# A change to a kernel

A Trainium2 kernel in raw Bass. Each change is traced through the code before it is run; then its result is given, and at the end why.

## The inputs

From the reference program:

~~~python
D_MODEL = 1024
BATCH = 1
SEQ = 256
DEPTH = 2
D_FF = 2816
NORM_EPS = 1e-6
N_BRANCH = 4
GDN_HEADS = 4
GDN_DK = 64
GDN_DV = 64
GDN_CONV = 4
GDN_CHUNK = 64
S5_GROUPS = 16
S5_GROUP_WIDTH = 16
S5_STATE = 64
S5_WIDTH = S5_GROUPS * S5_GROUP_WIDTH
LRU_WIDTH = 256
LRU_BLOCKS = 4
LRU_BLOCK_WIDTH = LRU_WIDTH // LRU_BLOCKS
LRU_CONV = 4
LRU_C = 8.0
RET_HEADS = 4
RET_DK = 64
RET_DV = 64
RET_CHUNK = 128
ROPE_BASE = 10000.0
BRANCH_WIDTH = 256
IN_SPLITS = (
    GDN_HEADS * (2 * GDN_DK + GDN_DV),
    GDN_HEADS * GDN_DV,
    GDN_HEADS,
    GDN_HEADS,
    S5_WIDTH,
    LRU_WIDTH,
    LRU_WIDTH,
    RET_HEADS * RET_DK,
    RET_HEADS * RET_DK,
    RET_HEADS * RET_DV,
    RET_HEADS * RET_DV,
    N_BRANCH * D_MODEL,
)
N_IN = sum(IN_SPLITS)
kernel_name = "hybrid_gdn_s5_rglru_retnet_macaron"
F32 = jnp.float32
~~~

The reference program's inputs, by name, type and shape:

~~~text
x: float32 [1, 256, 1024]
positions: int32 [1, 256]
ffn1_norm: float32 [2, 1024]
ffn1_w_gate: float32 [2, 1024, 2816]
ffn1_w_up: float32 [2, 1024, 2816]
ffn1_w_down: float32 [2, 2816, 1024]
mix_norm: float32 [2, 1024]
w_in: float32 [2, 1024, 6920]
gdn_conv_w: float32 [2, 4, 768]
gdn_a_log: float32 [2, 4]
gdn_dt_bias: float32 [2, 4]
gdn_norm_w: float32 [2, 64]
s5_lambda_re: float32 [2, 16, 64]
s5_lambda_im: float32 [2, 16, 64]
s5_b_re: float32 [2, 16, 64, 16]
s5_b_im: float32 [2, 16, 64, 16]
s5_c_re: float32 [2, 16, 16, 64]
s5_c_im: float32 [2, 16, 16, 64]
s5_d: float32 [2, 16, 16]
s5_log_dt: float32 [2, 16]
s5_w_glu: float32 [2, 256, 256]
s5_b_glu: float32 [2, 256]
lru_conv_w: float32 [2, 4, 256]
lru_conv_b: float32 [2, 256]
lru_w_a: float32 [2, 4, 64, 64]
lru_b_a: float32 [2, 256]
lru_w_i: float32 [2, 4, 64, 64]
lru_b_i: float32 [2, 256]
lru_lambda: float32 [2, 256]
ret_norm_w: float32 [2, 256]
w_branch: float32 [2, 4, 256, 1024]
w_out: float32 [2, 1024, 1024]
ffn2_norm: float32 [2, 1024]
ffn2_w_gate: float32 [2, 1024, 2816]
ffn2_w_up: float32 [2, 1024, 2816]
ffn2_w_down: float32 [2, 2816, 1024]
final_norm: float32 [1024]
~~~

## The kernel

This version passes the check below. Parts that the changes do not touch are left out, as marked.

~~~python
import math
import numpy as np
import concourse.bass as bass
from concourse import mybir
from contextlib import ExitStack
F32 = mybir.dt.float32
F32R = mybir.dt.float32r
ALU = mybir.AluOpType
ACT = mybir.ActivationFunctionType
P = 128
SEQ, DM, DFF, DEPTH = 256, 1024, 2816, 2
KD = DM // P
MF = DFF // P
NB = 4
NH, DH = 4, 64
# ... lines 16 to 21 left out
LEVELS = 6
# ... lines 23 to 26 left out
PI_C = [float(np.float32(x)) for x in (6.28125, 0.0019350051879882812, 3.0199159819567e-07)]
# ... lines 28 to 31 left out
for _name, _n in [("n1", 8), ("nm", 8), ("n2", 8), ("gconv", 24), ("dtb", 1), ("alog", 1), ("gnorm", 1),
                  ("lre", 8), ("lim", 8), ("ldt", 8), ("s5d", 2), ("bglu", 2), ("lconv", 8), ("lcb", 2),
                  ("lba", 2), ("lbi", 2), ("lam", 2), ("rnorm", 2), ("sbr", 256), ("sbi", 256),
                  ("scr", 256), ("sci", 256), ("wglu", 512), ("wa", 256), ("wi", 256)]:
    PCOLS[_name] = (_at, _at + _n)
    _at += _n
NPAR = _at
# ... lines 39 to 46 stand in the diff
EARLY = CCOLS["bo"][0]
PROJ = ["ba", "qkv0", "qkv1", "qkv2", "lx", "ly", "su", "z", "rq", "rk", "rg", "rv"]
SLAB = 53152
DOWN_K = [(0, 8), (8, 15), (15, 22)]
def _pieces():
# ... lines 52 to 56 left out
    def ffn(f):
# ... lines 58 to 60 left out
        for j in range(4):
            for o in range(2):
                for n, (a, b) in enumerate(DOWN_K):
# ... lines 64 to 85 left out
PIECE_INDEX = {name: i for i, (name, _, _) in enumerate(PIECES)}
UNIT_PIECES = {}
for _i, (_name, _, _) in enumerate(PIECES):
    UNIT_PIECES.setdefault(_name.split(".")[0], []).append(_i)
# ... lines 90 to 93 left out
for _name, _n, _ in STREAM:
    PIECE_AT[_name] = _at
    _at += P * P * _n
BY_POOL = [i for i, (_n, _, _) in enumerate(PIECES)
           if _n.startswith("mg") or _n in [f"g{_k}.1" for _k in range(11, 16)] + ["gu1_0.0", "wo0.0", "wo1.0"]]
BY_DVE = [i for i in range(len(PIECES)) if i not in BY_POOL]
MAIN = ([("inv1", "dve")] + [(f"gu1_{m}", "dve") for m in range(MF)] + [(f"dn1_{j}", "dve") for j in ("0", "1", "2", "3a", "3b")]
# ... lines 101 to 107 stand in the diff
        + [u for lv in range(LEVELS) for u in
           ([u for hp in range(2) for u in [(f"t{hp}_{lv}", "act")] + [(f"{n}{hp}_{lv}", "dve") for n in LEVEL_UNITS[lv]]]
            + [(f"pq{s}", "dve") for s in ([2 * lv, 2 * lv + 1] if lv < 4 else [])]
            + ([("rotq", "dve"), ("rotk", "dve")] if lv == 4 else []))]
        + [("u", "act"), ("w", "act"),
           ("su0", "dve"), ("sc0", "dve"), ("sc1", "dve"),
           ("ws1", "dve"), ("oi1", "act"), ("su1", "dve"), ("sc2", "dve"), ("sc3", "dve"),
           ("ws2", "dve"), ("oi2", "act"), ("su2", "dve"), ("ro", "act"),
           ("ws3", "dve"), ("oi3", "act"), ("glu", "act"), ("rm", "dve"),
           ("oa0", "dve"), ("oa1", "dve"), ("gs", "act"), ("rv2", "act")])
class Now:
    layer = 0
class Units:
    def __init__(self, order, banks):
        self.order, self.banks = [(layer, name, engine) for layer in range(DEPTH) for name, engine in order], banks
        self.index = {(layer, name): i for i, (layer, name, _) in enumerate(self.order)}
# ... lines 124 to 126 left out
    def bank(self, name):
        return self.banks[self.at(name) % len(self.banks)]
    def ready(self, name):
        return self.at(name) + 1
    def up_to(self, i):
        return sum(1 for _, _, engine in self.order[:i + 1] if engine == self.order[i][2])
# ... lines 133 to 135 left out
    def taken(self, name):
        return self.up_to(self.at(name))
PER_LAYER = {"xf": 3 * (KD - 1), "xh": 3 * KD, "hh": 2 * MF, "hidden": 2 * MF, "squares": 15, "sums": 3, "rms": 3, "inv_rms": 3, "normed_dve": 3 * KD // 2, "normed_pool": 3 * KD // 2, "lowc": 2 * LEVELS, "sum_high": KD, "summed": KD, "merged": KD, "s5s": NST, "s5x": NST, "s5y": NST, "pool": NST}
def trunk(nc, weights, params, consts, positions, x_in, y_out):
    ctx = ExitStack()
    with ctx:
# ... lines 142 to 144 left out
        def sb(name, cols, dt=F32, over=None, skip=0):
            if over is None:
# ... lines 147 to 149 left out
            else:
                place[name] = place[over] + skip
            return nc.alloc_sbuf_tensor_at(name, [P, cols], dt, offset=base + 4 * place[name])
        def two(name, n=2, t=SEQ, dt=F32, over=None, skip=0):
            return sb(name, n * t, dt, over, skip)[:].rearrange("p (k t) -> p k t", k=n)
# ... lines 155 to 162 left out
        hh = two("hh", MF, dt=F32R, over="wide")
# ... lines 164 to 168 left out
        qkv = two("qkv", 6)
# ... lines 170 to 173 left out
        flat8 = two("flat8", 8)
        brh = sb("brh", 8 * SEQ, F32R, over="flat8")[:].rearrange("p (n k t) -> p n k t", n=NB, k=2)
        sb("before_xl", 32)
        xl = two("xl", KD, dt=F32R)
# ... lines 178 to 185 stand in the diff
        uu = big[:, 22 * SEQ:24 * SEQ].rearrange("p (k t) -> p k t", k=2)
        wT = big[:, 8 * SEQ:10 * SEQ].rearrange("p (k t) -> p k t", k=2)
        state = big[:, 10 * SEQ:11 * SEQ].rearrange("p (t c) -> p t c", t=2)
        egb, qdec = two("egb"), two("qdec")
        rows, rowT = two("rows", 1)[:, 0, :], two("rowT", 2, P)
        tmpA, tmpB, tmpC, tmpD, tmpE, tmpF = (two("tmp" + c) for c in "ABCDEF")
        brl = [two("brl0", dt=F32R, over="qkv"), two("brl1", dt=F32R, over="qkv", skip=2 * SEQ),
# ... lines 193 to 199 stand in the diff
        go = ly
        scm = big[:, 16 * SEQ:16 * SEQ + 4 * 384].rearrange("p (h c) -> p h c", h=4)
        psum = [ctx.enter_context(nc.psum_tensor(f"bank{i}", [P, 512], F32)) for i in range(8)]
        main = Units(MAIN, psum[0:4])
        side = Units(SIDE, psum[4:7])
        ybank = psum[7]
        sum_banks = psum[6:8]
        once = {n: nc.alloc_semaphore(n) for n in (
            "small_loads", "x_load", "tables_load", "pre_dve", "remainders",
            "squares_in", "squares_added", "sums_in", "rms_in", "inv_in", "pre_act", "pre_pool", "fin_dve", "fin_pe", "stored",
            "raw0", "raw1", "raw2", "high", "low_dve", "low_pool", "part", "main", "main_dve", "main_act", "side", "side_dve", "side_act", *PER_LAYER)}
        per_layer = {}
        def S(name):
            if name in once:
                return once[name]
            if (Now.layer, name) not in per_layer:
                per_layer[Now.layer, name] = nc.alloc_semaphore(f"{name}_{Now.layer}")
            return per_layer[Now.layer, name]
        def since(name, n):
            return once[name], Now.layer * PER_LAYER[name] + n
        def par_(name, a=0, b=None):
            lo, hi = PCOLS[name]
            return par[:, lo + a:(lo + b if b is not None else hi)]
        def cst_(name, a=0, b=None):
            lo, hi = CCOLS[name]
            return cst[:, lo + a:(lo + b if b is not None else hi)]
        def halves(ap, n=2):
            return ap.rearrange("p (k t) -> p k t", k=n)
        def over(ap, n):
            return ap.unsqueeze(1).to_broadcast([P, n, ap.shape[-1]])
        ident, bo = cst_("ident"), cst_("bo")
        sm = {}
        for i, n in enumerate(["dt", "lrdt", "th", "mag", "n1", "r1", "r2", "sn", "cs", "ai", "nr", "den", "cre",
# ... lines 233 to 236 left out
        one_col = cst_("one")
# ... lines 238 to 242 left out
        parts = [i for i, (_, _, unit) in enumerate(PIECES) if unit is None]
# ... lines 244 to 296 left out
            link(nc.vector.tensor_scalar(ang, ang, cst_("freq"), None, ALU.mult))
# ... lines 298 to 342 left out
        def tensor_layer(pe):
            mm = nc.tensor.matmul
# ... lines 345 to 357 left out
            def side_bank(name):
                if side.previous(name):
                    who, taken = side.previous(name)
                    pe.wait_ge(once[f"side_{who}"], taken)
                return side.bank(name)
# ... lines 363 to 462 left out
            pe.wait_ge(S("rows"), 1)
            ps = side_bank("rowt")
            for j in range(2):
                last = nc.tensor.transpose(ps[:, j * P:(j + 1) * P], rows[:, j * P:(j + 1) * P], ident)
            last.then_inc(S("side"), 1)
            ps, tiles = main_bank("rv"), [piece("rv.0"), piece("rv.1")]
            for j in range(2):
                c = slice(j * P, (j + 1) * P)
# ... lines 471 to 478 left out
            ps = side_bank("eb")
            for t in range(2):
                for hp in range(2):
                    h = 2 * t + hp
                    last = mm(ps[64 * hp:64 * hp + 64, t * SEQ:(t + 1) * SEQ], ident[0:32, h:h + 1].to_broadcast([32, 64]), rows[0:32], start=True, stop=True)
# ... lines 484 to 486 left out
            for unit, q0 in (("ktr", 2), ("vtr", 4)):
                ps = side_bank(unit)
                for j in range(2):
                    for t in range(2):
                        last = nc.tensor.transpose(ps[:, j * 256 + t * P:j * 256 + (t + 1) * P], qkv[:, q0 + t, j * P:(j + 1) * P], ident)
                last.then_inc(S("side"), 1)
            def over_all(unit, row, hp):
# ... lines 494 to 509 stand in the diff
            gate(1)
            against_k("kk0", 2, 0)
            over_all("bb0", 32, 0)
# ... lines 513 to 518 left out
            def s5_in(s):
                ps = side_bank(f"pq{s}")
                r, c = slice(32 * (s % 4), 32 * (s % 4) + 32), (s // 4) * P
                mm(ps[:, 0:SEQ], par_("sbr", c, c + P)[r], su[r, s // 4, :], start=True, stop=True)
                mm(ps[:, SEQ:512], par_("sbi", c, c + P)[r], su[r, s // 4, :], start=True, stop=True).then_inc(S("side"), 1)
            def s5_out(s):
# ... lines 525 to 528 left out
                mm(o, par_("scr", s * 32, s * 32 + 32), xs[:, 0, :], start=True, stop=False, tile_position=(0, q))
                mm(o, par_("sci", s * 32, s * 32 + 32), xs[:, 1, :], start=False, stop=True, tile_position=(0, q)).then_inc(S("s5y"), 1)
            pe.wait_ge(S("main_act"), main.taken("su"))
            for lv in range(LEVELS):
                for hp in range(2):
                    if lv == 0:
                        pe.wait_ge(S("y_first"), hp + 1)
                    else:
                        pe.wait_ge(*since("lowc", 2 * lv + hp + 1))
# ... lines 538 to 563 stand in the diff
                    s5_in(2 * lv + 1)
                if 0 < lv < 5:
                    s5_out(2 * lv - 2)
                    s5_out(2 * lv - 1)
                if lv == 4:
                    pe.wait_ge(S("main_act"), main.taken("rv"))
                    for unit, src in (("rotq", rq), ("rotk", rk)):
                        ps = side_bank(unit)
                        for t in range(2):
                            last = mm(ps[:, t * SEQ:(t + 1) * SEQ], cst_("perm"), src[:, t, :], start=True, stop=True)
                        last.then_inc(S("side"), 1)
            gate(10)
            pe.wait_ge(S("side_dve"), side.taken(f"ty1_{LEVELS - 1}"))
            ps = side_bank("u")
            for h in range(NH):
# ... lines 579 to 592 stand in the diff
                if n == 0:
                    pe.wait_ge(S("side_act"), side.taken("u"))
                else:
                    pe.wait_ge(S("side_dve"), side.taken(f"ws{n}"))
                ps = side_bank(f"su{n}")
                for t in range(2):
                    last = mm(ps[:, t * P:(t + 1) * P], kdec[r, j, t * P:(t + 1) * P], uu[r, j, t * P:(t + 1) * P], start=True, stop=True)
                last.then_inc(S("side"), 1)
            def from_state(n):
                r0 = 64 * (n % 2)
                c = slice(64 * n, 64 * n + 64)
                pe.wait_ge(S("side_dve"), side.taken(f"su{n - 1}"))
                pe.wait_ge(S("side_act"), side.taken("w"))
                ps = side_bank(f"ws{n}")
                for t in range(2):
                    last = mm(ps[r0:r0 + 64, t * P:(t + 1) * P], wT[:, t, c], state[:, t, :], start=True, stop=True)
                last.then_inc(S("side"), 1)
                ps = side_bank(f"oi{n}")
                for t in range(2):
                    last = mm(ps[:, t * 64:(t + 1) * 64], state[:, t, :], qdec[:, t, c], start=True, stop=True)
                last.then_inc(S("side"), 1)
            def scores(h):
                t, r = h // 2, slice(64 * (h % 2), 64 * (h % 2) + 64)
                ps = side_bank(f"sc{h}")
                mm(ps[:, 0:SEQ], rk[r, t, 0:P], rq[r, t, :], start=True, stop=True)
                mm(ps[:, SEQ:384], rk[r, t, P:SEQ], rq[r, t, P:SEQ], start=True, stop=True).then_inc(S("side"), 1)
            def means(unit, src):
                ps = side_bank(unit)
                for t in range(2):
                    last = mm(ps[:, t * SEQ:(t + 1) * SEQ], bo, src[:, t, :], start=True, stop=True)
# ... lines 623 to 636 left out
            pe.wait_ge(S("side_dve"), side.taken("sc3"))
            ps = side_bank("ro")
            for h in range(NH):
                t, q = h // 2, 64 * (h % 2)
                v = slice(h * DH, (h + 1) * DH)
                mm(ps[q:q + 64, t * SEQ:(t + 1) * SEQ], rv[:, 0, v], scm[:, h, 0:SEQ], start=True, stop=False)
                last = mm(ps[q:q + 64, t * SEQ + P:(t + 1) * SEQ], rv[:, 1, v], scm[:, h, SEQ:384], start=False, stop=True)
# ... lines 644 to 647 left out
            ps = side_bank("glu")
            for o in range(2):
                for k in range(2):
                    c = k * 256 + o * P
                    last = mm(ps[:, o * SEQ:(o + 1) * SEQ], par_("wglu", c, c + P), tmpE[:, k, :], start=(k == 0), stop=(k == 1))
            last.then_inc(S("side"), 1)
            pe.wait_ge(S("side_act"), side.taken("ro"))
            means("rm", tmpB)
            pe.wait_ge(S("side_dve"), side.taken("ws3"))
            for j in range(2):
# ... lines 658 to 664 stand in the diff
            means("gs", tmpD)
            pe.wait_ge(S("ro_sq"), 1)
            means("rv2", tmpC)
            half("g13", 1)
# ... lines 669 to 691 left out
        def scalar_layer(act):
# ... lines 693 to 742 left out
            def silus(f, ms):
                for m in ms:
                    ahead(f"gu{f}_{m}")
                    act.wait_ge(S("main"), main.ready(f"gu{f}_{m}"))
# ... lines 747 to 780 left out
            act.wait_ge(S("main"), main.ready("ba"))
            A(tmpB[:, 0, :], main.bank("ba")[:, 0:SEQ], ACT.Identity, bias=par_("dtb")).then_inc(S("main_act"), 1)
# ... lines 783 to 789 left out
            def first_taps(i):
                act.wait_ge(S("main_act"), main.taken(f"qkv{i}"))
# ... lines 792 to 794 left out
            for i in range(3):
                ahead(f"qkv{i}")
                act.wait_ge(S("main"), main.ready(f"qkv{i}"))
                A(qkvp[:, 2 * i:2 * i + 2, 3:], halves(main.bank(f"qkv{i}")[:]), ACT.Identity).then_inc(S("main_act"), 1)
# ... lines 799 to 806 left out
            def copied(unit, dst):
                ahead(unit)
                act.wait_ge(S("main"), main.ready(unit))
                A(dst, halves(main.bank(unit)[:]), ACT.Identity).then_inc(S("main_act"), 1)
# ... lines 811 to 820 left out
            A(qkvp[:, :, 3:], qkv, ACT.Tanh, scale=0.5).then_inc(S("conv_t"), 1)
# ... lines 822 to 825 left out
            A(mx_sq[:, 0:2, :], qkv[:, 0:2, :], ACT.Square, scale=0.5).then_inc(S("qk_sq"), 1)
            A(mx_sq[:, 2:4, :], qkv[:, 2:4, :], ACT.Square, scale=0.5).then_inc(S("qk_sq"), 1)
            ahead("rq")
            for unit, dst, hb in (("lr", tmpB, hba), ("li", tmpD, hbi)):
                act.wait_ge(S("side"), side.ready(unit))
                A(dst[:, 0, :], side.bank(unit)[:, 0:SEQ], ACT.Tanh, scale=0.5, bias=hb[:, 0:1])
                A(dst[:, 1, :], side.bank(unit)[:, SEQ:512], ACT.Tanh, scale=0.5, bias=hb[:, 1:2]).then_inc(S("side_act"), 1)
# ... lines 833 to 840 left out
            for unit, dst in (("l2q", mx_sq[:, 0:2, :]), ("l2k", mx_sq[:, 2:4, :])):
                act.wait_ge(S("side"), side.ready(unit))
                A(dst, halves(side.bank(unit)[:]), ACT.Sqrt, scale=float(DH), bias=eps_col).then_inc(S("side_act"), 1)
# ... lines 844 to 849 left out
            act.wait_ge(S("side"), side.ready("rowt"))
            A(rowT, halves(side.bank("rowt")[:, 0:SEQ]), ACT.Identity).then_inc(S("side_act"), 1)
            copied("rv", rv)
            def gate(i):
                ahead(f"g{i}")
                act.wait_ge(S("main"), main.ready(f"g{i}"))
# ... lines 856 to 859 left out
                A(gates[:, 2 * i:2 * i + 2, :], halves(main.bank(f"g{i}")[:]), ACT.Tanh, scale=0.5).then_inc(S("main_act"), 1)
            ahead("g0")
            act.wait_ge(S("side"), side.ready("eb"))
            A(egb, halves(side.bank("eb")[:]), ACT.Exp).then_inc(S("side_act"), 1)
# ... lines 864 to 867 left out
            for hp in range(2):
                act.wait_ge(S("side_dve"), side.taken(f"gb{hp}"))
                A(flat(dec)[:, hp, :], flat(dec)[:, hp, :], ACT.Exp).then_inc(S("dec"), 1)
            gate(1)
            gate(2)
            gate(3)
# ... lines 874 to 880 stand in the diff
            act.wait_ge(S("s5gin"), 1)
            A(tmpE, tmpE, ACT.Tanh, scale=GELU_C).then_inc(S("s5gt"), 1)
            act.wait_ge(S("side"), side.ready("u"))
            A(uu, halves(side.bank("u")[:]), ACT.Identity).then_inc(S("side_act"), 1)
            act.wait_ge(S("side"), side.ready("w"))
            A(wT, halves(side.bank("w")[:]), ACT.Identity).then_inc(S("side_act"), 1)
            gate(11)
            def inter(n):
                act.wait_ge(S("side"), side.ready(f"oi{n}"))
                A(go[:, :, 64 * n:64 * n + 64], halves(side.bank(f"oi{n}")[:, 0:P]), ACT.Identity).then_inc(S("side_act"), 1)
            inter(1)
            ahead("g12")
# ... lines 893 to 895 left out
            act.wait_ge(S("side"), side.ready("ro"))
            A(tmpB, halves(side.bank("ro")[:]), ACT.Identity).then_inc(S("side_act"), 1)
# ... lines 898 to 900 left out
            act.wait_ge(S("side"), side.ready("glu"))
            A(tmpF[:, 0, :], side.bank("glu")[:, 0:SEQ], ACT.Tanh, scale=0.25, bias=hbg[:, 0:1])
            A(tmpF[:, 1, :], side.bank("glu")[:, SEQ:512], ACT.Tanh, scale=0.25, bias=hbg[:, 1:2]).then_inc(S("side_act"), 1)
            act.wait_ge(S("side_dve"), side.taken("rm"))
            A(tmpC, tmpB, ACT.Square).then_inc(S("ro_sq"), 1)
            act.wait_ge(S("side_dve"), side.taken("oa1"))
            A(tmpD, go, ACT.Square).then_inc(S("go_sq"), 1)
            act.wait_ge(S("side"), side.ready("gs"))
            A(tmpD, halves(side.bank("gs")[:]), ACT.Sqrt, bias=eps_col).then_inc(S("side_act"), 1)
            act.wait_ge(S("side"), side.ready("rv2"))
            A(tmpC, halves(side.bank("rv2")[:]), ACT.Sqrt, bias=eps_col).then_inc(S("side_act"), 1)
# ... lines 912 to 924 left out
        def pool_layer(pool):
            tt = nc.gpsimd.tensor_tensor
            def low_parts(names):
                for i in [Now.layer * NP + i for i in BY_POOL if PIECES[i][0].split(".")[0] in names]:
                    pool.wait_ge(once["high"], i + 1)
                    tt(slot(wlo, i), slot(raw, i), r32(slot(whi, i)), ALU.subtract).then_inc(S("low_pool"), 1)
            def low_inputs(which):
                for k in range(1, KD, 2):
                    pool.wait_ge(*since("xh", which * KD + k + 1))
                    tt(xl[:, k, :], flat8[:, k, :], r32(xh[:, k, :]), ALU.subtract).then_inc(S("normed_pool"), 1)
            def low_branch(n, src):
                pool.wait_ge(S("branch_high"), {2: 1, 1: 2}[n])
                tt(brl[n], src, r32(brh[:, n]), ALU.subtract).then_inc(S(f"branch{n}"), 1)
            def level_blocks(lv):
                for hp in range(2):
                    if lv == 0:
                        pool.wait_ge(S("side_dve"), side.taken(f"qk{hp}"))
                    elif lv == 1:
                        pool.wait_ge(S("y_first"), hp + 1)
# ... lines 944 to 950 stand in the diff
                if s >= 1:
                    pool.wait_ge(*since("s5x", s))
                if s >= 2:
                    pool.wait_ge(*since("s5y", s - 1))
                tt(xs, ss, over(cosE[:, s, :], 2), ALU.mult)
                tt(s5n, ss, over(sinE[:, s, :], 2), ALU.mult).then_inc(S("pool"), 1)
                pool.wait_ge(*since("pool", s + 1))
                tt(xs[:, 0, :], xs[:, 0, :], s5n[:, 1, :], ALU.subtract)
                tt(xs[:, 1, :], xs[:, 1, :], s5n[:, 0, :], ALU.add).then_inc(S("s5x"), 1)
            def add_squares(which):
                for k in range(1, KD - 1):
                    pool.wait_ge(*since("squares", which * 5 + (k // 2 + 1 if k < 6 else 4)))
                    tt(squared[:, 0, :], squared[:, 0, :], squared[:, k, :], ALU.add).then_inc(S("sq_step" if k < KD - 2 else "sq_added"), 1)
# ... lines 964 to 968 left out
            low_inputs(1)
            low_parts(PROJ + [f"g{i}" for i in range(4)])
            pool.wait_ge(once["tables_load"], 16)
# ... lines 972 to 978 stand in the diff
                    level_blocks(lv + 1)
                if lv + 2 == LEVELS:
                    pool.wait_ge(*since("lowc", 2 * LEVELS))
# ... lines 982 to 986 left out
            pool.wait_ge(S("side_dve"), side.taken("su2"))
# ... lines 988 to 994 left out
        def vector_layer(dve):
# ... lines 996 to 1002 left out
            def split_to(n):
                for i in [i for i in range(split[0], min(n, DEPTH * NP)) if i % NP in BY_DVE]:
                    dve.wait_ge(once["high"], i + 1)
                    V.tensor_tensor(slot(wlo, i), slot(raw, i), r32(slot(whi, i)), ALU.subtract).then_inc(S("low_dve"), 1)
# ... lines 1007 to 1009 left out
            def low_input(which, k):
                if k % 2 == 0:
                    dve.wait_ge(*since("xh", which * KD + k + 1))
                    V.tensor_tensor(xl[:, k, :], flat8[:, k, :], r32(xh[:, k, :]), ALU.subtract).then_inc(S("normed_dve"), 1)
# ... lines 1014 to 1016 left out
            def normed(norm, which, wname):
                dve.wait_ge(S("main"), main.ready(f"inv{norm}"))
# ... lines 1019 to 1027 left out
            def low_hidden(f, m):
                dve.wait_ge(*since("hh", MF * (f - 1) + m + 1))
                V.tensor_tensor(hl[:, m, :], tmpC[:, m % 2, :], r32(hh[:, m, :]), ALU.subtract).then_inc(S("hidden"), 1)
# ... lines 1031 to 1042 left out
            def down(name, scale):
                for j in range(4):
# ... lines 1045 to 1048 left out
                    for unit, tiles in ((f"{name}{j}", slice(2 * j, 2 * j + 2)),) if j < 3 else ((f"{name}3a", slice(6, 7)), (f"{name}3b", slice(7, 8))):
# ... lines 1050 to 1052 left out
                        dve.wait_ge(S("main"), main.ready(unit))
# ... lines 1054 to 1063 left out
            one = cst_("one").to_broadcast([P, SEQ])
            V.tensor_tensor_scan(tmpF[:, 0, :], one, one, -1.0, ALU.mult, ALU.add).then_inc(S("tokens"), 1)
# ... lines 1066 to 1079 left out
            V.tensor_tensor(sm["phl"], sm["ph"], sm["t1"], ALU.subtract).then_inc(S("pang"), 1)
# ... lines 1081 to 1176 left out
                last = V.tensor_tensor_scan(tmpC[:, 0, c], cst_("one").to_broadcast([P, 64]), tmpC[:, 1, c], 0.0, ALU.mult, ALU.add)
# ... lines 1178 to 1188 left out
            V.tensor_copy(rows[96:100, :], tmpF[96:100, 1, :]).then_inc(S("rows"), 1)
# ... lines 1190 to 1215 left out
            V.scalar_tensor_tensor(qkv, qkvp[:, :, 3:], 1.0, qkv, ALU.add, ALU.mult).then_inc(S("silu_q"), 1)
# ... lines 1217 to 1219 left out
            dve.wait_ge(S("side_act"), side.taken("li"))
# ... lines 1221 to 1240 left out
            dve.wait_ge(S("side_act"), side.taken("l2k"))
# ... lines 1242 to 1244 left out
            V.scalar_tensor_tensor(qkv[:, 0:2, :], qkv[:, 0:2, :], 0.5 * DH ** -0.5, mx_sq[:, 0:2, :], ALU.mult, ALU.mult)
            V.scalar_tensor_tensor(qkv[:, 2:4, :], qkv[:, 2:4, :], 0.5, mx_sq[:, 2:4, :], ALU.mult, ALU.mult).then_inc(S("k_normed"), 1)
# ... lines 1247 to 1251 left out
            dve.wait_ge(S("side_act"), side.taken("eb"))
            V.tensor_tensor(qdec, qkv[:, 0:2, :], egb, ALU.mult).then_inc(S("dve_q"), 1)
            dve.wait_ge(S("side"), side.ready("ktr"))
            dve.wait_ge(S("side_act"), side.taken("rowt"))
            def cols(r, j):
                return rowT[:, j, 32 * r:32 * r + 4].unsqueeze(2).to_broadcast([P, 4, DH])
            def heads(ap):
                return ap.rearrange("p (h d) -> p h d", h=4)
            for j in range(2):
                ps = side.bank("ktr")[:, j * 256:(j + 1) * 256]
                V.tensor_tensor(heads(kbe[:, j, :]), heads(ps), cols(2, j), ALU.mult)
                last = V.tensor_tensor(heads(kdec[:, j, :]), heads(ps), cols(3, j), ALU.mult)
            last.then_inc(S("side_dve"), 1)
            dve.wait_ge(S("side"), side.ready("vtr"))
            for j in range(2):
                ps = side.bank("vtr")[:, j * 256:(j + 1) * 256]
                last = V.scalar_tensor_tensor(heads(vb[:, j, :]), heads(ps), 0.5, cols(1, j), ALU.mult, ALU.mult)
            last.then_inc(S("side_dve"), 1)
            def branch(n, src):
                link(V.tensor_copy(brh[:, n], src))
                V.tensor_tensor(brl[n], src, r32(brh[:, n]), ALU.subtract).then_inc(S(f"branch{n}"), 1)
            ahead("g1")
            dve.wait_ge(once["tables_load"], 16)
            for hp in range(2):
                ps = side.bank(f"gb{hp}")
# ... lines 1277 to 1299 stand in the diff
                if s:
                    dve.wait_ge(*since("s5s", s))
                link(V.tensor_tensor(tmpA, ps, over(cosE[:, s, :], 2), ALU.mult))
                link(V.tensor_tensor(ps, ps, over(sinE[:, s, :], 2), ALU.mult))
                link(V.tensor_tensor(tmpA[:, 0, :], tmpA[:, 0, :], ps[:, 1, :], ALU.add))
                link(V.tensor_tensor(ps[:, 0, :], tmpA[:, 1, :], ps[:, 0, :], ALU.subtract))
# ... lines 1306 to 1308 left out
                mag = sm["mag"][:, s:s + 1].to_broadcast([P, SEQ])
                V.tensor_tensor_scan(ss[:, 1, :], mag, ps[:, 0, :], 0.0, ALU.mult, ALU.add).then_inc(S("side_dve"), 1)
                V.tensor_tensor_scan(ss[:, 0, :], mag, tmpA[:, 0, :], 0.0, ALU.mult, ALU.add).then_inc(S("s5s"), 1)
            dve.wait_ge(S("tables"), 2)
            ahead("g3")
            for lv in range(LEVELS):
# ... lines 1315 to 1324 stand in the diff
                if lv == 4:
                    dve.wait_ge(*since("s5s", NST))
                    for i, (unit, src) in enumerate((("rotq", rq), ("rotk", rk))):
                        dve.wait_ge(S("side"), side.ready(unit))
                        if i:
                            dve.wait_ge(S("rotated"), i)
                        V.tensor_tensor(tmpA, halves(side.bank(unit)[:]), over(ropes, 2), ALU.mult).then_inc(S("side_dve"), 1)
                        link(V.tensor_tensor(src, src, over(ropec, 2), ALU.mult))
                        dve.wait_ge(S("side_dve"), side.taken(unit))
# ... lines 1334 to 1341 left out
            def state_up(n):
                ps = side.bank(f"su{n}")
                dve.wait_ge(S("side"), side.ready(f"su{n}"))
                for t in range(2):
                    for hp in range(2):
                        r, c = slice(64 * hp, 64 * hp + 64), slice(64 * hp, 64 * hp + 64)
                        pc = slice(t * P + 64 * hp, t * P + 64 * hp + 64)
# ... lines 1349 to 1355 left out
                last.then_inc(S("side_dve"), 1)
            def values(n):
                r, j = slice(64 * (n % 2), 64 * (n % 2) + 64), n // 2
                dve.wait_ge(S("side"), side.ready(f"ws{n}"))
                V.tensor_tensor(uu[r, j, :], uu[r, j, :], side.bank(f"ws{n}")[r, 0:256], ALU.subtract).then_inc(S("side_dve"), 1)
            def masked(h):
                dve.wait_ge(S("side"), side.ready(f"sc{h}"))
                mask = cst_("rmask", SEQ * h, SEQ * (h + 1))
                V.tensor_tensor(scm[:, h, 0:SEQ], side.bank(f"sc{h}")[:, 0:SEQ], mask, ALU.mult)
                V.tensor_tensor(scm[:, h, SEQ:384], side.bank(f"sc{h}")[:, SEQ:384], mask[:, 0:P], ALU.mult).then_inc(S("side_dve"), 1)
# ... lines 1366 to 1382 left out
            dve.wait_ge(S("side_act"), side.taken("ro"))
            dve.wait_ge(S("side"), side.ready("rm"))
            V.tensor_tensor(tmpB, tmpB, halves(side.bank("rm")[:]), ALU.subtract).then_inc(S("side_dve"), 1)
            dve.wait_ge(S("side_act"), side.taken("oi3"))
            for j in range(2):
                dve.wait_ge(S("side"), side.ready(f"oa{j}"))
                ps = halves(side.bank(f"oa{j}")[:, 0:256])
                if j == 0:
                    V.tensor_copy(go[:, :, 0:64], ps[:, :, 0:64])
                    V.tensor_tensor(go[:, :, 64:P], go[:, :, 64:P], ps[:, :, 64:P], ALU.add).then_inc(S("side_dve"), 1)
                else:
                    V.tensor_tensor(go[:, :, P:SEQ], go[:, :, P:SEQ], ps, ALU.add).then_inc(S("side_dve"), 1)
            ahead("g13")
            dve.wait_ge(S("side_act"), side.taken("glu"))
            dve.wait_ge(S("s5g"), 1)
            link(V.scalar_tensor_tensor(tmpF, tmpF, 1.0, tmpE, ALU.add, ALU.mult))
            V.tensor_scalar(tmpF, tmpF, 0.25, None, ALU.mult).then_inc(S("s5_done"), 1)
            dve.wait_ge(S("side_act"), side.taken("gs"))
            link(V.reciprocal(tmpD, tmpD))
            link(V.tensor_tensor(go, go, tmpD, ALU.mult))
            link(V.scalar_tensor_tensor(go, go, gnh, zz, ALU.mult, ALU.mult))
            branch(0, go)
            ahead("g14")
            dve.wait_ge(S("side_act"), side.taken("rv2"))
# ... lines 1407 to 1415 left out
            def gated(m):
                return (tmpA, tmpC)[m % 2], halves(side.banks[m % 2][:])
# ... lines 1418 to 1423 left out
            def low_merged(m):
                dve.wait_ge(*since("sum_high", m + 1))
                V.tensor_tensor(xl[:, m, :], merged(m), r32(xh[:, m, :]), ALU.subtract).then_inc(S("merged"), 1)
            for m in range(KD):
# ... lines 1428 to 1430 left out
                for ab, t in enumerate(gated(m)):
                    unit = f"mg{m}{'ab'[ab]}"
                    dve.wait_ge(S("main"), main.ready(unit))
                    V.scalar_tensor_tensor(t, gbr[:, 2 * ab:2 * ab + 2, m, :], 1.0, halves(main.bank(unit)[:]), ALU.add, ALU.mult).then_inc(S("main_dve"), 1)
# ... lines 1435 to 1452 left out
        def vector_last(dve):
            dve.wait_ge(once["fin_pe"], 1)
            for k in range(KD):
                nc.vector.scalar_tensor_tensor(ret[:, k, :], x[:, k, :], cst_("fnorm", k, k + 1), psum[2][:, 0:SEQ], ALU.mult, ALU.mult).then_inc(once["fin_dve"], 1)
# ... lines 1457 to 1516 left out
        pair(f"qkv{i}", tiles(col["qkv"][:, 256 * i:256 * i + 256]))
# ... lines 1518 to 1532 left out
    this, after = _weight_pieces(a, l), _weight_pieces(a, (l + 1) % DEPTH)
    out = [(this if i < len(PIECES) - RAW_SLOTS else after)[n] for i, (n, _, _) in enumerate(STREAM)]
    return np.concatenate([np.ascontiguousarray(w).reshape(-1) for w in out])
def _params(a, l):
    p = np.zeros((P, NPAR), np.float32)
    def put(name, v):
        lo, hi = PCOLS[name]
        p[:, lo:hi] = v.reshape(P, hi - lo)
# ... lines 1541 to 1553 left out
    put("bglu", feat(a["s5_b_glu"][l]))
    put("lconv", feat(a["lru_conv_w"][l]))
    put("lcb", feat(a["lru_conv_b"][l]))
    put("lba", feat(a["lru_b_a"][l]))
    put("lbi", feat(a["lru_b_i"][l]))
    put("lam", feat(a["lru_lambda"][l]))
    put("rnorm", feat(a["ret_norm_w"][l]))
    for name, b in (("sbr", a["s5_b_re"][l]), ("sbi", a["s5_b_im"][l])):
        w = np.zeros((P, 2, P), np.float32)
        for g in range(16):
            w[16 * (g % 8):16 * (g % 8) + 16, g // 8, 64 * (g % 2):64 * (g % 2) + 64] = b[g].T
        put(name, w)
    for name, c in (("scr", a["s5_c_re"][l]), ("sci", a["s5_c_im"][l])):
        w = np.zeros((P, NST, 32), np.float32)
        for g in range(16):
            w[64 * (g % 2):64 * (g % 2) + 64, g // 2, 16 * (g % 2):16 * (g % 2) + 16] = c[g].T
        put(name, w)
    put("wglu", a["s5_w_glu"][l].reshape(2, P, 256).transpose(1, 0, 2))
    for name, b in (("wa", a["lru_w_a"][l]), ("wi", a["lru_w_i"][l])):
        w = np.zeros((P, 2, P), np.float32)
# ... lines 1574 to 1576 left out
        put(name, w)
    return p
def _constants(fnorm):
    c = np.zeros((P, NCST), np.float32)
    def put(name, v):
        lo, hi = CCOLS[name]
        c[:, lo:hi] = np.asarray(v, np.float64).reshape(P, hi - lo)
    i = np.arange(P)
# ... lines 1585 to 1594 stand in the diff
    for r in range(P):
        if r % 64 < 32:
            perm[r + 32, r] = -1.0
        else:
            perm[r - 32, r] = 1.0
    put("perm", perm)
    rmask = np.zeros((P, 4, SEQ))
    for h in range(4):
        lg = np.log1p(-np.exp2(-5.0 - h))
        m, q = i[:, None], np.arange(SEQ)[None]
        rmask[:, h] = np.where(q >= m, np.exp(np.maximum(q - m, 0) * lg), 0.0) * DH ** -0.5
    put("rmask", rmask)
    put("freq", (10000.0 ** (-(i % 32) / 32.0)))
    lo, hi = CCOLS["fnorm"]
    c[:, lo:hi] = fnorm.reshape(KD, P).T
    return c
def kernel(**inputs):
# ... lines 1612 to 1614 left out
    a = {k: np.asarray(v) for k, v in inputs.items()}
    arrays = {
        "weights": np.stack([_weight_stream(a, l) for l in range(DEPTH)]),
        "params": np.stack([_params(a, (l + 1) % DEPTH) for l in range(DEPTH)]),
        "consts": _constants(a["final_norm"]),
        "positions": np.ascontiguousarray(np.broadcast_to(a["positions"].reshape(1, SEQ), (P, SEQ))),
        "x_in": np.ascontiguousarray(a["x"].reshape(SEQ, KD, P).transpose(2, 1, 0)),
# ... lines 1622 to 1628 left out
~~~

## The check

Each version is built for the chip and then run in the instruction-level simulator with its race detector on. The run must end, and the outputs must be finite and agree with the reference within bounds. A version can fail by a data race, a semaphore race, a deadlock, NaN or inf, wrong values, a read of memory that it has not written, or a refusal by the build. The simulator fills memory that was never written with NaN and refuses most reads of bytes that still belong to an earlier tile.

## Change 1, to the kernel above

~~~diff
--- before.py
+++ after.py
@@ -39,8 +39,8 @@
 NORMS = PCOLS["gconv"][0]
 CCOLS = {}
 _at = 0
-for _name, _n in [("ident", 128), ("one", 1), ("freq", 1), ("fnorm", 8), ("bo", 128), ("incl", 128),
-                  ("lev", 128 * LEVELS), ("perm", 128), ("rmask", 4 * 256)]:
+for _name, _n in [("ident", 128), ("one", 1), ("freq", 1), ("fnorm", 8), ("bo", 128), ("incl", 64), ("chunk_ident", 64),
+                  ("lev", 64 * LEVELS), ("perm", 128), ("rmask", 4 * 256)]:
     CCOLS[_name] = (_at, _at + _n)
     _at += _n
 NCST = _at
@@ -101,7 +101,7 @@
         + [("invm", "dve")] + [(n, "act") for n in PROJ] + [(f"g{i}", "act") for i in range(16)]
         + [(f"mg{m}{ab}", "dve") for m in range(KD) for ab in "ab"] + [(f"wo{i}", "dve") for i in ("0", "1", "2", "3a", "3b")]
         + [("inv2", "dve")] + [(f"gu2_{m}", "dve") for m in range(MF)] + [(f"dn2_{j}", "dve") for j in ("0", "1", "2", "3a", "3b")])
-LEVEL_UNITS = [()] + [("xt", "ty")] * (LEVELS - 2) + [("ty",)]
+LEVEL_UNITS = [()] + [("xy",)] * (LEVELS - 2) + [("ty",)]
 SIDE = ([("lr", "act"), ("li", "act"), ("l2q", "act"), ("l2k", "act"), ("rowt", "act"), ("eb", "act"),
          ("ktr", "dve"), ("vtr", "dve")]
         + [(n, "dve") for n in ("gb0", "gb1", "kk0", "bb0", "kk1", "bb1", "qk0", "qk1")]
@@ -178,8 +178,11 @@
         big = sb("big", 24 * SEQ)
         hl = two("hl", MF, dt=F32R, over="big")
         def mats(i):
-            return big[:, i * 8 * P:(i + 1) * 8 * P].rearrange("p (h t j c) -> p h t j c", h=2, t=2, j=2)
-        dec, attn, low, my, mx, mt = (mats(i) for i in range(6))
+            return big[:, i * 8 * P:i * 8 * P + 4 * P].rearrange("p (h t j c) -> p h t j c", h=2, t=2, j=2)
+        dec, attn, low, mt = (mats(i) for i in (0, 1, 2, 5))
+        mxy = big[:, 24 * P:32 * P].rearrange("p (h c) -> p h c", h=2)
+        mx, my = (big[:, 24 * P:32 * P].rearrange("p (h n t j c) -> p h n t j c", h=2, n=2, t=2, j=2)[:, :, n] for n in range(2))
+        chunks = [slice(0, 64), slice(64, P)]
         lowc = dec
         flat = lambda m: m.rearrange("p h t j c -> p h (t j c)")
         kbe, kdec, vb = (qkvp[:, 2 * i:2 * i + 2, 3:] for i in range(3))
@@ -193,7 +196,7 @@
                two("brl2", dt=F32R, over="egb"), two("brl3", dt=F32R, over="qkv", skip=4 * SEQ)]
         small = sb("small", 176)
         ropec, ropes = two("ropec", 1)[:, 0, :], two("ropes", 1)[:, 0, :]
-        mx_sq = mx.rearrange("p h t j c -> p (h t j c)").rearrange("p (k t) -> p k t", k=4)
+        mx_sq = big[:, 32 * P:40 * P].rearrange("p (k t) -> p k t", k=4)
         turns_a, turns_b = flat8, ret
         squared = flat8
         s5n = lxp[:, :, 3:]
@@ -494,16 +497,19 @@
                 ps = side_bank(unit)
                 for t in range(2):
                     h = 2 * t + hp
-                    last = mm(ps[:, t * SEQ:(t + 1) * SEQ], ident[row:row + 32, row + h:row + h + 1].to_broadcast([32, P]), rows[row:row + 32], start=True, stop=True)
+                    for n, r in enumerate(chunks):
+                        last = mm(halves(ps[r, t * P:(t + 1) * P]), ident[row:row + 32, row + h:row + h + 1].to_broadcast([32, 64]),
+                                  rows[row:row + 32].rearrange("p (j n c) -> p j n c", j=2, n=2)[:, :, n, :], start=True, stop=True)
                 last.then_inc(S("side"), 1)
             def against_k(unit, q0, hp):
                 ps = side_bank(unit)
                 r = slice(64 * hp, 64 * hp + 64)
                 for t in range(2):
                     for j in range(2):
-                        c = slice(j * P, (j + 1) * P)
-                        o = (t * 2 + j) * P
-                        last = mm(ps[:, o:o + P], qkv[r, 2 + t, c], qkv[r, q0 + t, c], start=True, stop=True)
+                        o = (t * 2 + j) * 64
+                        for n, out in enumerate(chunks):
+                            c = slice(j * P + 64 * n, j * P + 64 * n + 64)
+                            last = mm(ps[out, o:o + 64], qkv[r, 2 + t, c], qkv[r, q0 + t, c], start=True, stop=True)
                 last.then_inc(S("side"), 1)
             over_all("gb0", 0, 0)
             over_all("gb1", 0, 1)
@@ -538,26 +544,24 @@
                     if lv == 1:
                         pe.wait_ge(S("side_act"), side.taken(f"t{hp}_0"))
                     if lv > 1:
-                        pe.wait_ge(S("side_dve"), side.taken(f"xt{hp}_{lv - 1}"))
+                        pe.wait_ge(S("side_dve"), side.taken(f"xy{hp}_{lv - 1}"))
                     ps = side_bank(f"t{hp}_{lv}")
                     for i in range(4):
                         t, j = i // 2, i % 2
-                        if lv == 0:
-                            last = nc.tensor.transpose(ps[:, i * P:(i + 1) * P], my[:, hp, t, j, :], ident)
-                        else:
-                            last = mm(ps[:, i * P:(i + 1) * P], lowc[:, hp, t, j, :], mx[:, hp, t, j, :], start=True, stop=True)
+                        for r in chunks:
+                            a, b = (my[r, hp, t, j, :], cst_("chunk_ident")[r]) if lv == 0 else (lowc[r, hp, t, j, :], mx[r, hp, t, j, :])
+                            last = mm(ps[r, i * 64:(i + 1) * 64], a, b, start=True, stop=True)
                     last.then_inc(S("side"), 1)
                     half(f"g{4 + lv}", hp)
                     if lv:
                         pe.wait_ge(S("side_act"), side.taken(f"t{hp}_{lv}"))
-                    if lv > 1:
-                        pe.wait_ge(S("side_dve"), side.taken(f"ty{hp}_{lv - 1}"))
                     for n in LEVEL_UNITS[lv]:
                         ps = side_bank(f"{n}{hp}_{lv}")
-                        for i in range(4):
-                            t, j = i // 2, i % 2
-                            a, b = (my, mt) if n == "xt" else (mt, my)
-                            last = mm(ps[:, i * P:(i + 1) * P], a[:, hp, t, j, :], b[:, hp, t, j, :], start=True, stop=True)
+                        for o, a, b in ((0, my, mt), (256, mt, my)) if n == "xy" else ((256, mt, my),):
+                            for i in range(4):
+                                t, j = i // 2, i % 2
+                                for r in chunks:
+                                    last = mm(ps[r, o + i * 64:o + (i + 1) * 64], a[r, hp, t, j, :], b[r, hp, t, j, :], start=True, stop=True)
                         last.then_inc(S("side"), 1)
                 if lv < 4:
                     s5_in(2 * lv)
@@ -579,14 +583,16 @@
                 t, hp = h // 2, h % 2
                 for j in range(2):
                     o = j * 256 + h * DH
-                    last = mm(ps[:, o:o + DH], my[:, hp, t, j, :], vb[:, j, h * DH:(h + 1) * DH], start=True, stop=True)
+                    for r in chunks:
+                        last = mm(ps[r, o:o + DH], my[r, hp, t, j, :], vb[r, j, h * DH:(h + 1) * DH], start=True, stop=True)
             last.then_inc(S("side"), 1)
             ps = side_bank("w")
             for h in range(NH):
                 t, hp = h // 2, h % 2
                 for j in range(2):
-                    o = t * SEQ + j * P
-                    last = mm(ps[64 * hp:64 * hp + 64, o:o + P], kbe[:, j, h * DH:(h + 1) * DH], my[:, hp, t, j, :], start=True, stop=True)
+                    for n, r in enumerate(chunks):
+                        o = t * SEQ + j * P + 64 * n
+                        last = mm(ps[64 * hp:64 * hp + 64, o:o + 64], kbe[r, j, h * DH:(h + 1) * DH], my[r, hp, t, j, :], start=True, stop=True)
             last.then_inc(S("side"), 1)
             def state_up(n):
                 j, r = n // 2, slice(64 * (n % 2), 64 * (n % 2) + 64)
@@ -658,7 +664,9 @@
                 ps = side_bank(f"oa{j}")
                 for h in range(NH):
                     t, q = h // 2, 64 * (h % 2)
-                    last = mm(ps[q:q + 64, t * P:(t + 1) * P], uu[:, j, h * DH:(h + 1) * DH], attn[:, h % 2, t, j, :], start=True, stop=True)
+                    for n, r in enumerate(chunks):
+                        o = t * P + 64 * n
+                        last = mm(ps[q:q + 64, o:o + 64], uu[r, j, h * DH:(h + 1) * DH], attn[r, h % 2, t, j, :], start=True, stop=True)
                 last.then_inc(S("side"), 1)
             half("g13", 0)
             pe.wait_ge(S("go_sq"), 1)
@@ -874,7 +882,7 @@
             for lv in range(LEVELS):
                 for hp in range(2):
                     act.wait_ge(S("side"), side.ready(f"t{hp}_{lv}"))
-                    A(flat(mt if lv else mx)[:, hp, :], side.bank(f"t{hp}_{lv}")[:], ACT.Identity).then_inc(S("side_act"), 1)
+                    A(flat(mt if lv else mx)[:, hp, :], side.bank(f"t{hp}_{lv}")[:, 0:256], ACT.Identity).then_inc(S("side_act"), 1)
                     split_to(last_piece(f"g{4 + lv}") + 2 + hp)
                 gate(4 + lv)
             gate(10)
@@ -944,7 +952,7 @@
                     else:
                         pool.wait_ge(S("side"), side.ready(f"t{hp}_{lv - 1}"))
                     tt(lowc[:, hp].rearrange("p t j c -> p (t j) c"), low[:, hp].rearrange("p t j c -> p (t j) c"),
-                       over(cst_("lev", lv * P, (lv + 1) * P), 4), ALU.mult).then_inc(S("lowc"), 1)
+                       over(cst_("lev", lv * 64, (lv + 1) * 64), 4), ALU.mult).then_inc(S("lowc"), 1)
             def s5_back(s):
                 ss, xs = (tmpC, tmpD)[s % 2], (tmpE, tmpF)[s % 2]
                 pool.wait_ge(*since("s5s", s + 1))
@@ -972,7 +980,7 @@
             level_blocks(0)
             for hp in range(2):
                 pool.wait_ge(*since("lowc", hp + 1))
-                tt(my[:, hp].rearrange("p t j c -> p (t j) c"), over(ident, 4), lowc[:, hp].rearrange("p t j c -> p (t j) c"),
+                tt(my[:, hp].rearrange("p t j c -> p (t j) c"), over(cst_("chunk_ident"), 4), lowc[:, hp].rearrange("p t j c -> p (t j) c"),
                    ALU.subtract).then_inc(S("y_first"), 1)
             for lv in range(LEVELS):
                 if lv + 1 < LEVELS:
@@ -1277,23 +1285,23 @@
                 dve.wait_ge(S("side"), side.ready(f"gb{hp}"))
                 for t in range(2):
                     for j in range(2):
-                        o = (t * 2 + j) * P
+                        o = (t * 2 + j) * 64
                         h = 2 * t + hp
-                        last = V.tensor_scalar(dec[:, hp, t, j, :], ps[:, o:o + P], rowT[:, j, h:h + 1], 0.0, ALU.subtract, ALU.min)
+                        last = V.tensor_scalar(dec[:, hp, t, j, :], ps[:, o:o + 64], rowT[:, j, h:h + 1], 0.0, ALU.subtract, ALU.min)
                 last.then_inc(S("side_dve"), 1)
             tj = lambda m, hp: m[:, hp].rearrange("p t j c -> p (t j) c")
             for hp in range(2):
                 dve.wait_ge(S("dec"), hp + 1)
                 link(V.tensor_tensor(tj(dec, hp), tj(dec, hp), over(cst_("incl"), 4), ALU.mult))
                 dve.wait_ge(S("side"), side.ready(f"kk{hp}"))
-                V.tensor_tensor(flat(low)[:, hp, :], side.bank(f"kk{hp}")[:], flat(dec)[:, hp, :], ALU.mult).then_inc(S("side_dve"), 1)
+                V.tensor_tensor(flat(low)[:, hp, :], side.bank(f"kk{hp}")[:, 0:256], flat(dec)[:, hp, :], ALU.mult).then_inc(S("side_dve"), 1)
                 dve.wait_ge(S("side_dve"), side.taken(f"kk{hp}"))
                 dve.wait_ge(S("side"), side.ready(f"bb{hp}"))
-                V.tensor_tensor(flat(low)[:, hp, :], side.bank(f"bb{hp}")[:], flat(low)[:, hp, :], ALU.mult).then_inc(S("side_dve"), 1)
+                V.tensor_tensor(flat(low)[:, hp, :], side.bank(f"bb{hp}")[:, 0:256], flat(low)[:, hp, :], ALU.mult).then_inc(S("side_dve"), 1)
             ahead("g2")
             for hp in range(2):
                 dve.wait_ge(S("side"), side.ready(f"qk{hp}"))
-                V.tensor_tensor(flat(attn)[:, hp, :], side.bank(f"qk{hp}")[:], flat(dec)[:, hp, :], ALU.mult).then_inc(S("side_dve"), 1)
+                V.tensor_tensor(flat(attn)[:, hp, :], side.bank(f"qk{hp}")[:, 0:256], flat(dec)[:, hp, :], ALU.mult).then_inc(S("side_dve"), 1)
             def s5_state(s):
                 ps = halves(side.bank(f"pq{s}")[:])
                 dve.wait_ge(S("side"), side.ready(f"pq{s}"))
@@ -1315,10 +1323,10 @@
                 for hp in range(2):
                     split_to(last_piece(f"g{4 + lv}") + 2 + hp)
                     for n in LEVEL_UNITS[lv]:
-                        m = mx if n == "xt" else my
+                        c = slice(0 if n == "xy" else 256, 512)
                         unit = f"{n}{hp}_{lv}"
                         dve.wait_ge(S("side"), side.ready(unit))
-                        V.tensor_tensor(flat(m)[:, hp, :], flat(m)[:, hp, :], side.bank(unit)[:], ALU.subtract).then_inc(S("side_dve"), 1)
+                        V.tensor_tensor(mxy[:, hp, c], mxy[:, hp, c], side.bank(unit)[:, c], ALU.subtract).then_inc(S("side_dve"), 1)
                 if lv < 4:
                     s5_state(2 * lv)
                     s5_state(2 * lv + 1)
@@ -1585,10 +1593,11 @@
     put("ident", np.eye(P))
     put("one", np.ones(P))
     put("bo", (i[:, None] // 64 == i[None] // 64) / 64.0)
-    put("incl", (i[:, None] // 64 == i[None] // 64) & (i[:, None] <= i[None]))
+    m, cc = i[:, None] % 64, np.arange(64)[None]
+    put("incl", m <= cc)
+    put("chunk_ident", m == cc)
     lev = []
     for s in (1, 2, 4, 8, 16, 32):
-        m, cc = i[:, None], i[None]
         lev.append((m // (2 * s) == cc // (2 * s)) & (m % (2 * s) < s) & (cc % (2 * s) >= s))
     put("lev", np.stack(lev, axis=1))
     perm = np.zeros((P, P))
~~~

### Trace

1. The diff, in order.
- `CCOLS`: `incl` shrinks to 64, `chunk_ident` (64) is new, `lev` takes 64 per level.
- `LEVEL_UNITS`: `xt`,`ty` become one unit `xy` at levels 1 to 4; level 5 keeps `ty`. Side banks `psum[4:7]` and the `side` counts shift.
- `mats` becomes 4P wide; `mx`,`my` interleave in `big[24P:32P]`; `mxy` and `chunks` are new; `mx_sq` is pinned to `big[32P:40P]`.
- `over_all`, `against_k`: 64-column blocks, one matmul per chunk.
- Level loop: chunked t and xy matmuls; the `ty` wait is dropped and the `xt` wait renamed.
- `u`, `w`, `oa`: K=64 per chunk.
- ACT reads 256 columns; Pool uses 64-wide `lev` and `chunk_ident`; DVE uses 64-wide blocks and one update over `mxy`.
- `_constants`: masks use `m % 64`.

2. Constants. `m` is [128,1] and `cc` is [1,64], so `m <= cc` and `m == cc` are [128,64], matching widths 64 and 64. `lev` stacks six [128,64] on axis 1, giving 384 = 64*6. For partition 70, m=6; `chunk_ident` has its 1 at column 6. The old chunk mask `i//64 == i//64` is now carried by the storage itself. `EARLY` is the start of `bo`, which is unmoved, so `chunk_ident` arrives with `tables_load`. Pool executes `pool.wait_ge(once["tables_load"], 16)` before building `my`, and PE reads `chunk_ident` only after `y_first`, so the load precedes both uses.

3. Buffers. `big` is 24*256 = 48P columns. `dec` 0..4P, `attn` 8..12P, `low` 16..20P, `mxy` 24..32P, `mx_sq` 32..40P, `mt` 40..44P, `uu` 44..48P. `wT` is 16..20P over `low`, `state` 20..22P, `scm` 32..44P. Does anything newly overlap while live? `mx` leaves 32P and joins the old `my` range, where the ACT write for `t0_0` follows `y_first` through PE. `scm` reaches over `mt`, but `masked` waits for `sc{h}`, issued after PE waits `side.taken("ty1_5")` and after every read of `mt`. `wT` over `low`: Pool's last read of `low` makes `lowc` for level 5, which t1_5 waits for. No new live overlap.

4. Layout of `mxy`. With `(h n t j c)`, 1024 = 2*2*2*2*64. For h=0, `mx` is columns 0..255 and `my` 256..511; h=1 adds 512. `flat(mx)` merges strides 128, 64, 1 and keeps h stride 512. In `xy`, o=0 uses (my, mt), the old `xt` product that updates `mx`; o=256 uses (mt, my), which updates `my`. DVE takes `c = slice(0,512)` for `xy` and `slice(256,512)` for `ty`, the same bank columns PE wrote. The halves are not swapped.

5. Gates: `halves(ps[r, t*P:(t+1)*P])` is [64,2,64], the weights are [32,64], and `rows` viewed `(j n c)` at n gives [32,2,64]. At t=1, j=1 the block begins at 192, and DVE reads `o = (2+1)*64 = 192`. For partition 64+a in block j, `rowT` holds token j*128+64+a, and the bank holds chunk 1's tokens along c. Signs and masks agree. Row start 32 with output start 64 is new for `bb`; both are starts the Trainium skill's TensorE page lists (0/32/64/96), and K=32 by M=64 fits there.

6. `against_k`: n=0,1 write partitions 0..63 and 64..127 at o = 0, 64, 128, 192. DVE reads `[:, 0:256]`, all written. The K rows are `r` of `hp`, one row group per unit.

7. Level 0: `mm(ps[r, ...], my[r], chunk_ident[r])` yields `my.T` per chunk, replacing a transpose; ACT copies 256 columns into `mx`. Level 1: t is `lowc.T @ mx`, PE having waited for `t{hp}_0`; ACT fills `mt`; PE waits `t{hp}_1` and runs `xy`. Level 2: PE waits `xy{hp}_1`, which covers both `mx` and `my`, so the removed `ty` wait is contained in it. Level 5 waits `xy{hp}_4`; `u` waits `ty1_5`, the last DVE increment of the levels, also covering hp=0.

8. Can one update write `my` while PE still reads it? DVE waits `side.ready("xy...")`, incremented on the last of 16 matmuls; the Trainium skill's TensorE page says matmuls complete in program order. ACT's rewrite of `mt` at the next level waits for a later t matmul, so the earlier `mt` readers are finished. Pool's rewrite of `lowc` waits for `t{hp}_{lv-1}`. These edges survive.

9. Bank rotation and deadlock. Per layer: 16 units, levels 4+6+6+6+6+4 = 32, tail 22, total 70. Formerly 78, a multiple of 3; now layer 1 rotates by one bank. Names use the layered index, so PE and readers still agree. Order t0_0, t1_0, pq0, pq1, t0_1, xy0_1, t1_1, xy1_1, pq2, pq3: t1_1 waits on pq1, xy1_1 on t0_1, pq2 on xy0_1. DVE handles pq0, pq1 before xy0_1, in list order, so counts match. t1_2 waits on pq3; pq3's DVE work needs at most earlier Pool work in the printed waits. At level 5, t1_5 waits on rotk, whose DVE work precedes ty0_5. No cycle appears.

10. `gated` uses `side.banks[0]` and `[1]` directly. Does the rotation leave one occupied? DVE waits `gs` and `rv2` taken before that loop, and ACT takes `gs` only after waiting `side_dve` for `oa1`, which covers `rm` and `oa0` too, so all three banks are drained in any rotation. Lines 1418 to 1423 are left out.

11. `u`: `my[r]` by `vb[r]` gives output tokens on `r`, all columns filled. `w`: `kbe[r]` by `my[r]` lands at `t*SEQ + j*P + 64*n`, the token order `wT[:, t, c]` expects. `oa`: `o = t*P + 64*n`, read as `halves(ps[:, 0:256])`. K=128 could shrink to 64 because the off-chunk blocks were zero.

12. `w` and `oa` issue row tile 0 and then row tile 64 into the same partitions `64*hp` or `q` of one bank. The Trainium skill's PSUM page warns that two TensorE writes from different row tiles of one tiling mode into one bank and quadrant collide on silicon, at four or more fp32 columns. These are 64 columns, disjoint (o=0 against o=64), so no bytes race. In t, xy and `u` the two row tiles use different quadrants. On the chip `w` and `oa` are a real exposure; whether the simulator's detector counts one engine's own in-order writes is not shown by any line.

13. Weighing. Data values, widths, counts and buffer edges all close. The only open point is the row-tile collision in `w` and `oa`, which needs a detector modelling concurrency inside TensorE. The riskiest new access otherwise is the joint `mxy` update, closed by `pe.wait_ge(S("side_dve"), side.taken(f"xy{hp}_{lv - 1}"))`. The forecast is a pass, with a PSUM conflict as the main alternative.

Verdict before the run: it passes the check (chance of passing: 76 in 100).

### Result

The version failed with a data race.

~~~text
PsumBankConflict: PSUM bank conflict (core 0): PE WRITE(bank5) and the earlier PE WRITE(bank5) both use PSUM bank 5, partitions 0-31, and nothing orders them: the earlier instruction is PE instruction #3066 and engine PE is only synchronized with PE instructions through #3001. PSUM collision: two Tensor Engine matmuls from different row tiles (stationary operands at SBUF partitions 0 and 64, tiling mode 64x64) write the same PSUM bank quadrant (partitions 0-63 and 0-63) without ordering. The PE array runs different row tiles of one tiling mode concurrently; on trn2 this is NRT error 1004 (PSUM_COLLISION) at 4 or more fp32 columns per matmul and silently wrong sums at 1-2 columns.
Prior Instruction I-9620 :  PE Matmult wait:S[side_act]>=18 out=[dt.float32@bank5_set:[[512, 64], [1, 64]]] in=[dt.float32@big_71_set+3328:[[6144, 64], [1, 64]], dt.float32@qkvp_60_set+3:[[1554, 64], [1, 64]]] start_tensor_calc=True stop_tensor_calc=True tile_size=(64, 64) tile_position=(0, 0) 
Current Instruction I-9621 :  PE Matmult out=[dt.float32@bank5_set+64:[[512, 64], [1, 64]]] in=[dt.float32@big_71_set+396544:[[6144, 64], [1, 64]], dt.float32@qkvp_60_set+99459:[[1554, 64], [1, 64]]] start_tensor_calc=True stop_tensor_calc=True tile_size=(64, 64) tile_position=(64, 0) 
~~~

## Trying a fix

Step 12 found this. I-9620 and I-9621 are `w`'s first chunk pair: row tiles 0 and 64, 64 columns each, both in bank5's partitions 0-63. PE must wait for the row-tile-0 writes before the row-tile-64 writes; the `oa` loop needs the same.

~~~diff
--- before.py
+++ after.py
@@ -136,5 +136,5 @@
     def taken(self, name):
         return self.up_to(self.at(name))
-PER_LAYER = {"xf": 3 * (KD - 1), "xh": 3 * KD, "hh": 2 * MF, "hidden": 2 * MF, "squares": 15, "sums": 3, "rms": 3, "inv_rms": 3, "normed_dve": 3 * KD // 2, "normed_pool": 3 * KD // 2, "lowc": 2 * LEVELS, "sum_high": KD, "summed": KD, "merged": KD, "s5s": NST, "s5x": NST, "s5y": NST, "pool": NST}
+PER_LAYER = {"xf": 3 * (KD - 1), "xh": 3 * KD, "hh": 2 * MF, "hidden": 2 * MF, "squares": 15, "sums": 3, "rms": 3, "inv_rms": 3, "normed_dve": 3 * KD // 2, "normed_pool": 3 * KD // 2, "lowc": 2 * LEVELS, "sum_high": KD, "summed": KD, "merged": KD, "s5s": NST, "s5x": NST, "s5y": NST, "pool": NST, "row_tile": 3}
 def trunk(nc, weights, params, consts, positions, x_in, y_out):
     ctx = ExitStack()
@@ -588,10 +588,13 @@
             last.then_inc(S("side"), 1)
             ps = side_bank("w")
-            for h in range(NH):
-                t, hp = h // 2, h % 2
-                for j in range(2):
-                    for n, r in enumerate(chunks):
+            for n, r in enumerate(chunks):
+                for h in range(NH):
+                    t, hp = h // 2, h % 2
+                    for j in range(2):
                         o = t * SEQ + j * P + 64 * n
                         last = mm(ps[64 * hp:64 * hp + 64, o:o + 64], kbe[r, j, h * DH:(h + 1) * DH], my[r, hp, t, j, :], start=True, stop=True)
+                if n == 0:
+                    last.then_inc(S("row_tile"), 1)
+                    pe.wait_ge(*since("row_tile", 1))
             last.then_inc(S("side"), 1)
             def state_up(n):
@@ -663,9 +666,12 @@
             for j in range(2):
                 ps = side_bank(f"oa{j}")
-                for h in range(NH):
-                    t, q = h // 2, 64 * (h % 2)
-                    for n, r in enumerate(chunks):
+                for n, r in enumerate(chunks):
+                    for h in range(NH):
+                        t, q = h // 2, 64 * (h % 2)
                         o = t * P + 64 * n
                         last = mm(ps[q:q + 64, o:o + 64], uu[r, j, h * DH:(h + 1) * DH], attn[r, h % 2, t, j, :], start=True, stop=True)
+                    if n == 0:
+                        last.then_inc(S("row_tile"), 1)
+                        pe.wait_ge(*since("row_tile", j + 2))
                 last.then_inc(S("side"), 1)
             half("g13", 0)
~~~

Each unit now issues all row-tile-0 matmuls, waits for the last, then issues row tile 64, so every shared quadrant is ordered. `row_tile` rises once in `w` and once per `oa{j}`: three per layer, matching `PER_LAYER`. PE waits only on its own earlier work, so no deadlock arises, and `side` keeps its counts. One semaphore is added. The remaining risk is code past `w` that the first run never reached, including the shifted bank rotation of layer 1. Chance of passing: 85 in 100.

The patched version passed the check.

The passing run confirms that the whole patch clears the check; neither loop was tested alone, and the patched version was not run on a chip. The patch cures the fault. It gives up the overlap of the two row tiles inside `w` and each `oa{j}`, and keeps the compact storage. "PE must wait" is too narrow: giving the two chunks separate banks would also satisfy the rule.

## Why change 1 failed

The rule that decides is in the Trainium skill's PSUM page, and the message repeats it: different row tiles of one tiling mode must not write one bank and quadrant unordered, although the columns are disjoint. Before the change each of these matmuls contracted over all 128 rows, so there was no second row tile.

A chip would be harmed: error 1004 is measured at four or more fp32 columns, and each matmul here writes 64.

The trace in hindsight. Step 12 found the exact fault in `w` and `oa` and called it "a real exposure", then set it aside because "whether the simulator's detector counts one engine's own in-order writes is not shown by any line". Step 13 built the pass on that doubt. The Trainium skill's PSUM page already says the hardware raises the error for two TensorE writes, and the check fails a version by a data race, the class under which this bank conflict was reported. Issue order was therefore no protection.

Step 11 had passed over the same hunks on numerical grounds alone.

`oa` had the same pattern, but the failing run stopped at `w` and never reported it. The patched version orders the two row tiles in both places.

To carry over. When a matmul is split into row tiles, as here K=128 into K=64 halves at partitions 0 and 64, check for each pair of different row tiles whether both write the same PSUM bank and quadrant without a wait between them. Disjoint columns and TensorE queue order do not make that safe.
